# A change to a kernel

A Trainium2 kernel in Tile. Each change is traced through the code before it is run; then its result is given, and at the end why.

## The inputs

From the reference program:

~~~python
D_MODEL = 1024
BATCH = 1
SEQ = 128
DEPTH = 1
DEC_BATCH = 1
DEC_SEQ = 1024
PAST_LEN = 128
GRID_W = 64
EPS = 1e-6
D_SSD = 2 * D_MODEL
SSD_HEADDIM = 64
SSD_HEADS = D_SSD // SSD_HEADDIM
SSD_STATE = 128
SSD_GROUPS = 4
SSD_CONV = 3
SSD_CHUNK = 128
BC_W = SSD_GROUPS * SSD_STATE
CONV_CH = D_SSD + 2 * BC_W
D_SGU = D_MODEL
SGU_CHUNK = 128
SGU_GROUP_DIM = 128
SGU_GROUPS = D_SGU // SGU_GROUP_DIM
D_FF = 2816
FFN_CONV = 3
SPLIT_Z = D_SSD
SPLIT_XBC = SPLIT_Z + CONV_CH
SPLIT_DT = SPLIT_XBC + 2 * SSD_HEADS
SPLIT_U = SPLIT_DT + D_SGU
SPLIT_V = SPLIT_U + D_SGU
SPLIT_GA = SPLIT_V + D_MODEL
IN_COLS = SPLIT_GA + D_MODEL
kernel_name = "hybrid_ssd_sgu_convffn_flow_step"
_first_inputs = setup_inputs
_narrow_inputs = setup_inputs
~~~

The reference program's inputs, by name, type and shape:

~~~text
x_prompt: float32 [1, 128, 1024]
x_sample: float32 [1, 1024, 1024]
state_ssd_fwd: float32 [1, 1, 32, 64, 128]
state_ssd_bwd: float32 [1, 1, 32, 64, 128]
c: float32 [1, 1024]
c_ctx: float32 [1024]
w_mod: float32 [1, 1024, 6144]
b_mod: float32 [1, 6144]
norm_mix_pre: float32 [1, 1024]
norm_mix_post: float32 [1, 1024]
norm_ffn_pre: float32 [1, 1024]
norm_ffn_post: float32 [1, 1024]
w_in: float32 [1, 1024, 9280]
ssd_conv_w: float32 [1, 3, 3072]
ssd_conv_b: float32 [1, 3072]
ssd_a_log: float32 [1, 2, 32]
ssd_dt_bias: float32 [1, 2, 32]
ssd_d: float32 [1, 32]
ssd_norm: float32 [1, 2048]
sgu_norm_w: float32 [1, 1024]
sgu_norm_b: float32 [1, 1024]
sgu_w: float32 [1, 8, 128, 128]
sgu_b: float32 [1, 8, 128]
w_branch_ssd: float32 [1, 2048, 1024]
w_branch_sgu: float32 [1, 1024, 1024]
w_out: float32 [1, 1024, 1024]
ffn_w_up: float32 [1, 1024, 5632]
ffn_conv_w: float32 [1, 3, 3, 5632]
ffn_conv_b: float32 [1, 5632]
ffn_w_down: float32 [1, 2816, 1024]
~~~

## The kernel

This version passes the check below. Parts that the changes do not touch are left out, as marked.

~~~python
import concourse.bass as bass
import concourse.tile as tile
from concourse import mybir
F32 = mybir.dt.float32
F32R = mybir.dt.float32r
AF = mybir.ActivationFunctionType
ALU = mybir.AluOpType
AX = mybir.AxisListType
PSUM = bass.MemoryType.PSUM
DRAM = bass.MemoryType.DRAM
EPS = 1e-6
T = 1152
NL = 1024
NC = 9
NTB = 3
TB = 384
GW = T + 1
NFF = 22
P_G1, P_G2, P_BM, P_C = 0, 8, 16, 64
P_CW, P_CB, P_D, P_SN = 80, 152, 176, 192
P_DT, P_AL, P_LW, P_LB = 208, 209, 210, 218
P_PM, P_PF = 226, 234
NPAR = 242
P_FW, P_FB = 0, 396
MT_DT, MT_U, MT_B, MT_C, MT_X, MT_Z, MT_GA, MT_GB = 0, 1, 9, 13, 17, 33, 49, 57
NGATE = [1, 1, 1, 0, 1, 1, 1, 0, 1, 1, 1, 0, 1, 1, 1, 0, 0]
NACT = 4
NXM, NWM, GBUF = 4, 10, 7
LAG0 = 12
LASTK = 4
P_SCAN, P_HT, P_MOD, P_DECAY = 50, 100, 200, 200
def gcol(t):
    return t if t < NL else t + 1
def segs(t0, t1):
    out = []
    if t0 < NL:
        out.append((t0, min(t1, NL), 0))
    if t1 > NL:
        out.append((max(t0, NL), t1, 1))
    return out
class Weights:
    def __init__(self, nc, pool, plan, ahead_load=3):
        self.nc, self.pool, self.plan = nc, pool, plan
        self.raw, self.parts, self.room = {}, {}, {}
        self.nl = self.ns = self.nu = 0
        self.al = ahead_load
    def _load(self):
        src = self.plan[self.nl]
        w = self.pool.tile([128, 512], F32, tag="wr", name=f"wr{self.nl}", bufs=3)
        self.nc.sync.dma_start(w if len(src.shape) == 2 else w.rearrange("p (k m) -> p k m", m=src.shape[2]), src)
        self.raw[self.nl] = w
        self.nl += 1
    def _split(self):
        i = self.ns
        w = self.raw.pop(i)
        if i in self.room:
            hi, lo = self.room[i]()
        else:
            hi = self.pool.tile([128, 512], F32R, tag="wh", name=f"wh{i}", bufs=4)
            lo = self.pool.tile([128, 512], F32R, tag="wl", name=f"wl{i}", bufs=4)
        self.nc.scalar.copy(hi, w)
        self.nc.vector.tensor_tensor(lo, w, hi.bitcast(F32), op=ALU.subtract)
        self.parts[i] = (hi, lo)
        self.ns += 1
    def advance(self, n):
        for _ in range(n):
            if self.ns < len(self.plan):
                while self.nl <= self.ns:
                    self._load()
                self._split()
            while self.nl < min(self.ns + self.al, len(self.plan)):
                self._load()
    def take(self, n):
        out = []
        for _ in range(n):
            while self.ns <= self.nu:
                self.advance(1)
            out.append(self.parts.pop(self.nu))
            self.nu += 1
        return out
def body(tc, A, O):
    nc = tc.nc
    V, S, PE, SP, GP = nc.vector, nc.scalar, nc.tensor, nc.sync, nc.gpsimd
    RT = "right"
    def pool(name, bufs=1, **kw):
        if kw.get("space") != DRAM:
            kw["reuse_waits"] = "tile"
        cm = tc.tile_pool(name=name, bufs=bufs, **kw)
        return cm, cm.__enter__()
    def close(*cms):
        for cm in cms:
            cm.__exit__(None, None, None)
    dr_cm, dr = pool("dram", space=DRAM)
    c_cm, cp = pool("const")
    h_cm, hp = pool("hT")
    w_cm, wp = pool("w")
    acs_scr = dr.tile([16, 2, 2, NC, 128], F32, name="acs_scr")
    ysgu_scr = dr.tile([8, 128, T], F32, name="ysgu_scr")
    yssd_scr = dr.tile([16, 128, GW], F32, name="yssd_scr")
    ga_scr = dr.tile([8, 128, T], F32, name="ga_scr")
    gb_scr = dr.tile([8, 128, T], F32, name="gb_scr")
    x1_scr = dr.tile([NC, 128, 1024], F32, name="x1_scr")
    g_scr = dr.tile([NFF, 128, T], F32, name="g_scr")
    gate_scr = dr.tile([4, 1024], F32, name="gate_scr")
    par = cp.tile([128, NPAR], F32, name="par")
    SP.dma_start(par, A["par"])
    cst = cp.tile([128, 4, 128], F32, name="cst")
    SP.dma_start(cst, A["cst"])
    ident, Lo, Up, ones = (cst[:, i, :] for i in range(4))
    mhalf = cp.tile([128, 1], F32, name="mhalf")
    GP.memset(mhalf, -0.5)
    epst = cp.tile([128, 1], F32, name="epst")
    GP.memset(epst, EPS)
    ssq = cp.tile([128, T], F32, name="ssq")
    modc = cp.tile([128, 48, 2], F32, name="modc")
    gate_mts = [MT_GA + i for i in range(8)] + [MT_GB + i for i in range(8)]
    seq0 = [MT_DT, MT_B, MT_C, MT_X]
    rounds = []
    for q in range(17):
        r = []
        if q + 1 < 16:
            r.append(MT_X + q + 1)
# ... lines 123 to 131 left out
    def both(mts):
        return [A["w_in"][mt, :, 4 * i:4 * i + 4] for mt in mts for i in range(2)]
# ... lines 134 to 162 left out
    W = Weights(nc, wp, plan)
    def mod_load(tile_, b, chs=(0, 1)):
        hs = {}
        for ch in chs:
            for r in range(2):
                hs[ch, r] = tile_(f"wmod{b}{ch}{r}").rearrange("p (k m) -> p k m", k=4)
                SP.dma_start(hs[ch, r], A["w_mod"][b, ch, r])
        return hs
    class cond:
        pass
    def cond_cols(pool_):
        cond.cs = pool_.tile([128, 8, 32], F32, name="cs")
        V.memset(cond.cs, 0.0)
        S.activation(cond.cs[:, :, 0:2], par[:, P_C:P_C + 16].rearrange("p (k s) -> p k s", s=2), AF.Silu)
    def mod_block(tile_, ps, b, hs):
        chs = sorted({ch for ch, _ in hs})
        for i, ch in enumerate(chs):
            for r in range(2):
                for j in range(4):
                    PE.matmul(ps[32 * j:32 * j + 32, 256 * i:256 * i + 256], lhsT=cond.cs[:, 4 * r + j, :], rhs=hs[ch, r][:, j, :],
                              start=r == 0, stop=r == 1, tile_position=(0, 32 * j))
        n = 256 * len(chs)
        row = tile_(f"modrow{b}{chs[0]}")[:, :n]
        S.copy(row, ps[:, :n])
        return row, 4 * b + 2 * chs[0], n // 128
    def mod_cols(tile_, ps, pt, b, hs, goff=None):
        row, c0, n = mod_block(tile_, ps, b, hs)
        for i in range(n):
            PE.transpose(pt[:, 128 * i:128 * i + 128], row[:, 128 * i:128 * i + 128], ident)
        m = modc[:, c0:c0 + n, :]
        V.tensor_reduce(m, pt[:, :128 * n].rearrange("p (i j s) -> p i s j", i=n, j=4)[:, :, 0:2, :], axis=AX.X, op=ALU.add)
        V.tensor_tensor(m, m, par[:, P_BM + c0:P_BM + c0 + n].unsqueeze(2).to_broadcast([128, n, 2]), op=ALU.add)
        if goff is not None:
            o = goff + c0 % 8
            V.scalar_tensor_tensor(m, m, 1.0, par[:, o:o + n].unsqueeze(2).to_broadcast([128, n, 2]), op0=ALU.add, op1=ALU.mult)
    def mod_dot(wt, junk, cc, m):
        for s in range(2):
            V.scalar_tensor_tensor(junk if s == 0 else wt, wt, 1.0, cc[:, s, :], op0=ALU.mult, op1=ALU.mult,
                                   accum_out=modc[:, m, s:s + 1])
    def mod_finish(c0, w=None, one=0.0):
        m = modc[:, c0:c0 + 8, :]
        V.tensor_tensor(m, m, par[:, P_BM + c0:P_BM + c0 + 8].unsqueeze(2).to_broadcast([128, 8, 2]), op=ALU.add)
        if w is not None:
            V.scalar_tensor_tensor(m, m, one, par[:, w:w + 8].unsqueeze(2).to_broadcast([128, 8, 2]), op0=ALU.add, op1=ALU.mult)
    def mod_rows(ps, room, gi, c0):
        PE.transpose(ps[:16, :128], modc[:, c0:c0 + 8, :].rearrange("p k s -> p (k s)"), ident)
        row = room[:16, :128]
        S.copy(row, ps[:16, :128])
        for s in range(2):
            SP.dma_start(gate_scr[2 * gi + s:2 * gi + s + 1, :].rearrange("o (k m) -> (o k) m", m=128), row[s:16:2, :])
    hh = hp.tile([128, 8, T], F32R, tag="hh", name="hh")
    hl = hp.tile([128, 8, T], F32R, tag="hl", name="hl")
    def rstd(x, n):
        V.tensor_scalar(x, x, 1.0 / n, EPS, op0=ALU.mult, op1=ALU.add)
        GP.tensor_tensor(x, x, mhalf.to_broadcast([128, x.shape[1]]), op=ALU.pow)
    def queue_behind(later, earlier):
        tc.add_manual_dep(later.ins, earlier.ins.name,
                          mybir.DependencyInfo(mybir.DependencyClass.NoSync, mybir.DependencyReason.DATA), reason="order")
    def build_hT(f, ps, hh, hl, t0, xs, ks, seg_shift, seg_scale):
# ... lines 222 to 224 left out
        for j, k in enumerate(ks):
            for i, x in enumerate(xs):
                PE.transpose(pv[:, j, 128 * i:128 * i + 128], x[:, 128 * k:128 * k + 128], ident)
        for j, k in enumerate(ks):
            for a, b, s in segs(t0, t0 + n):
                S.activation(fv[:, j, a - t0:b - t0], pv[:, j, a - t0:b - t0], AF.Identity,
                             scale=modc[:, 8 * seg_scale + k, s:s + 1], bias=modc[:, 8 * seg_shift + k, s:s + 1])
        hi, lo = (h[:, ks[0]:ks[0] + nk, t0:t0 + n] for h in (hh, hl))
        V.tensor_copy(hi, fv)
        V.tensor_tensor(lo, fv, hi.bitcast(F32), op=ALU.subtract)
    def gemm_cm(ps, parts, kh, kl, cols, first=True, last=True):
        n = len(parts) * 4
        for k in range(n):
            wh, wl = (p.rearrange("p (k m) -> p k m", m=128)[:, k % 4, :] for p in parts[k // 4])
            xh, xl = kh[:, k, cols], kl[:, k, cols]
            PE.matmul(ps, lhsT=wh, rhs=xh, start=first and k == 0, stop=False)
            PE.matmul(ps, lhsT=wh, rhs=xl, start=False, stop=False)
            PE.matmul(ps, lhsT=wl, rhs=xh, start=False, stop=last and k == n - 1)
# ... lines 243 to 247 left out
    def tbank(name):
        return pt_.tile([128, 512], F32, tag="t", name=name)
    def gbank(name):
        return pg.tile([128, 512], F32, tag="g", name=name)
    sr_cm, spr = pool("ssdR", side=RT)
    pad = spr.tile([128, T + 3], F32, name="pad")
    V.memset(pad, 0.0)
    V.memset(ssq, 0.0)
    TD = 640
    xd = spr.tile([128, T], F32, tag="z", name="xd")[:, :TD]
# ... lines 258 to 260 left out
    rs = ap.tile([128, NC], F32, name="rs0")
    xt = [ap.tile([128, 1024], F32, tag="x", name=f"x{c}", bufs=9) for c in range(NC)]
    def mtile(name):
        if name.startswith("wmod"):
            return ap.tile([128, 1024], F32, tag="wmod", name=name, bufs=NWM)
        return ap.tile([128, 1024], F32, tag="modrow", name=name, bufs=1)
    def x_load(tb):
        for c in range(3 * tb, 3 * tb + 3):
            SP.dma_start(xt[c], A["x"][128 * c:128 * c + 128, :])
    def x_norm(tb):
        r = slice(3 * tb, 3 * tb + 3)
        for c in range(3 * tb, 3 * tb + 3):
            jk = ap.tile([128, 1024], F32, tag="xj", name=f"xj{c}", bufs=2)
            S.activation(jk, xt[c], AF.Square, accum_out=rs[:, c:c + 1])
        rstd(rs[:, r], 1024)
        for c in range(3 * tb, 3 * tb + 3):
            V.tensor_scalar(xt[c], xt[c], rs[:, c:c + 1], None, op0=ALU.mult)
    def hT0(tb, ks):
        for k in ks:
            f = ap.tile([128, TB], F32, tag="hf", name=f"hf{tb}{k}", bufs=2)
            build_hT(f, tbank(f"pht{tb}{k}"), hh, hl, TB * tb, xt[3 * tb:3 * tb + 3], [k], 0, 1)
    def pad_in(tb, ps):
        for t0, t1, s in segs(TB * tb, TB * tb + TB):
            S.copy(pad[:, gcol(t0) + 1:gcol(t0) + 1 + t1 - t0], ps[:, t0 - TB * tb:t1 - TB * tb])
    def quarter(tb, ps, part, kq):
        for k in (2 * kq, 2 * kq + 1):
            wh, wl = (p.rearrange("p (k m) -> p k m", m=128)[:, k % 4, :] for p in part)
            xh, xl = hh[:, k, TB * tb:TB * tb + TB], hl[:, k, TB * tb:TB * tb + TB]
            PE.matmul(ps, lhsT=wh, rhs=xh, start=k == 0, stop=False)
            PE.matmul(ps, lhsT=wh, rhs=xl, start=False, stop=False)
            PE.matmul(ps, lhsT=wl, rhs=xh, start=False, stop=k == 7)
    def mod_load0(kq):
        return {b: mod_load(mtile, b, (kq % 2,)) for b in (kq // 2, 2 + kq // 2)}
    def mod_cols0(kq, hs):
        for b in (kq // 2, 2 + kq // 2):
            bank = tbank(f"pm{b}{kq}")
            with tc.high_priority(offset=P_MOD):
                mod_cols(mtile, bank[:, :256], bank[:, 256:], b, hs[b], P_G1 if b >= 2 else None)
    mw = [None] * 4
    x_load(0)
    mw[0] = mod_load0(0)
    W.advance(2)
    x_load(1)
    mw[1] = mod_load0(1)
    x_load(2)
    mw[2] = mod_load0(2)
    mw[3] = mod_load0(3)
    pu = [[gbank(f"pu0{tb}")[:, :TB] for tb in range(NTB)],
          [p.tile([128, 512], F32, tag=t, name=f"pu1{t}")[:, :TB] for p, t in ((pyo, "yo"), (pyd, "yd"), (pst, "st"))]]
    parts = {}
    def start(kq, tbs):
        for tb in tbs:
            if kq == 0:
                x_norm(tb)
            with tc.high_priority(offset=P_HT):
                hT0(tb, (2 * kq, 2 * kq + 1))
            for i in range(2):
                quarter(tb, pu[i][tb], parts[kq // 2][i], kq)
            if kq == 3:
                for j in range(2):
                    lo, hi = max(TB * tb, TD * j), min(TB * tb + TB, (TD, T)[j])
                    if lo < hi:
                        r = slice(64 * j, 64 * j + 64)
                        S.activation(xd[r, lo - TD * j:hi - TD * j], pu[0][tb][r, lo - TB * tb:hi - TB * tb],
                                     AF.Identity, bias=par[r, P_DT:P_DT + 1])
                pad_in(tb, pu[1][tb])
    mod_cols0(0, mw[0])
    parts[0] = W.take(2)
    start(0, (0, 1))
    mod_cols0(1, mw[1])
    start(1, (0, 1))
    start(0, (2,))
    start(1, (2,))
    W.advance(2)
    parts[1] = W.take(2)
    mod_cols0(2, mw[2])
    mod_cols0(3, mw[3])
    start(2, range(3))
    W.advance(2)
    start(3, range(3))
    close(a_cm)
    def inproj(sink):
        parts = W.take(2)
        for tb in range(NTB):
            ps = gbank("gps")[:, :TB]
            gemm_cm(ps, parts, hh, hl, slice(TB * tb, TB * tb + TB))
            W.advance(1 if tb else 0)
            sink(tb, ps)
            yield
    pending = []
    def run_unit(u, step=None):
        gen, tails = u
        for _ in gen:
            if pending:
                pending.pop(0)()
            if step:
                step()
        while pending:
            pending.pop(0)()
        pending.extend(tails)
    k_cm, kp = pool("tok")
    nb = kp.tile([128, NC, 64], F32, name="nb")
    wst = kp.tile([128, NC, 64], F32, name="wst")
    cdk = kp.tile([128, 8, 2, 32], F32, name="cdk")
    sb_cm, spb = pool("ssdB")
    u_cm, up = pool("dt")
    lndt = up.tile([128, NC, 64], F32, name="lndt")
    def softplus():
        e = up.tile([128, TD], F32, tag="dte", name="dte")
        s2 = up.tile([128, TD], F32, name="dts2")
        pl = up.tile([128, TD], F32, name="dtp")
        S.activation(e, xd, AF.Abs)
        S.activation(e, e, AF.Exp, scale=-1.0)
        V.tensor_scalar(pl, e, 2.0, None, op0=ALU.add)
        V.reciprocal(pl, pl)
        V.tensor_tensor(e, e, pl, op=ALU.mult)
        S.activation(s2, e, AF.Square)
        V.tensor_scalar(pl, s2, 1.0 / 17, None, op0=ALU.mult)
        for n in range(7, 0, -1):
            V.scalar_tensor_tensor(pl, pl, 1.0 / (2 * n + 1), s2, op0=ALU.add, op1=ALU.mult)
        V.scalar_tensor_tensor(pl, pl, 1.0, e, op0=ALU.add, op1=ALU.mult)
        V.tensor_scalar(xd, xd, 0.0, None, op0=ALU.max)
        V.scalar_tensor_tensor(xd, pl, 2.0, xd, op0=ALU.mult, op1=ALU.add)
        acol = up.tile([128, 1], F32, name="acol")
        S.activation(acol, par[:, P_AL:P_AL + 1], AF.Exp)
        V.tensor_scalar(acol, acol, -1.0, None, op0=ALU.mult)
        V.tensor_scalar(xa, xd, acol, None, op0=ALU.mult)
    xa = up.tile([128, TD], F32, name="xa")
    dtt = up.tile([128, NC, 64], F32, name="dtt")
    adt = up.tile([128, NC, 64], F32, name="adt")
    acst = up.tile([128, NC, 64], F32, name="acst")
    tot = up.tile([128, NC, 64], F32, name="tot")
    def decays():
        for src, dst in ((xd, dtt), (xa, adt)):
            ps = tbank("pdt")
            for i in range(4):
                PE.transpose(ps[:, 128 * i:128 * i + 128], src[:, 128 * i:128 * i + 128], ident)
            pv = ps.rearrange("p (c m) -> p c m", m=128)
            S.copy(dst[:, 0:4, :], pv[:, :, 0:64])
            V.tensor_copy(dst[:, 5:9, :], pv[:, :, 64:128])
        ps = tbank("pdt4")
        for j, src in enumerate((xd, xa)):
            PE.transpose(ps[:, 128 * j:128 * j + 128], src[:, 512:640], ident)
        for j, dst in enumerate((dtt, adt)):
            V.tensor_copy(dst[:, 4, :], ps[:, 128 * j:128 * j + 64])
        for d in range(2):
            a_d = adt[:, :, 32 * d:32 * d + 32]
            for lhs, dst in (((Lo, Up)[d], acst), (ones, tot)):
                pv = tbank(f"pacs{d}")[:, :288].rearrange("p (c h) -> p c h", h=32)
                PE.matmul(pv, lhsT=lhs, rhs=a_d, start=True, stop=True)
                V.tensor_copy(dst[:, :, 32 * d:32 * d + 32], pv)
        rows = up.tile([64, NC, 128], F32, name="rows")
        for b in range(3):
            ps = tbank(f"prow{b}")
            for i in range(3):
                PE.transpose(ps[:64, 128 * i:128 * i + 128], acst[:, 3 * b + i, :], ident)
            V.tensor_copy(rows[:, 3 * b:3 * b + 3, :], ps[:64, :384].rearrange("p (c m) -> p c m", m=128))
        for d in range(2):
            for h in range(2):
                SP.dma_start(acs_scr[:, d, h], rows[32 * d + h:32 * d + 32:2, :, :])
        V.tensor_scalar(lndt, dtt, 1e-18, None, op0=ALU.max)
        S.activation(lndt, lndt, AF.Ln)
        V.tensor_tensor(nb, lndt, acst, op=ALU.subtract)
        V.tensor_tensor(wst, tot, acst, op=ALU.subtract)
        S.activation(wst, wst, AF.Exp)
        V.tensor_tensor(wst, wst, dtt, op=ALU.mult)
        S.activation(cdk[:, :, 0, :], tot[:, 0:8, 0:32], AF.Exp)
        for k in range(8):
            S.activation(cdk[:, k, 1, :], tot[:, 7 - k, 32:64], AF.Exp)
    groups, xq = {}, {}
    def silu(x, room=None):
        t = pad[:, 1:1 + x.shape[1]] if room is None else room
        S.activation(t, x, AF.Tanh)
        V.scalar_tensor_tensor(x, t, 1.0, x, op0=ALU.add, op1=ALU.mult)
        if room is None:
            GP.memset(pad[:, NL + 1:NL + 2], 0.0)
    V.tensor_scalar(par[:, P_CW:P_CB + 24], par[:, P_CW:P_CB + 24], 0.5, None, op0=ALU.mult)
    def conv_gen(dst, cch, inp=True):
        if inp:
            yield from inproj(pad_in)
        w = [par[:, P_CW + 24 * i + cch:P_CW + 24 * i + cch + 1] for i in range(3)]
        S.activation(dst, pad[:, 1:1 + GW], AF.Identity, scale=w[1], bias=par[:, P_CB + cch:P_CB + cch + 1])
        V.scalar_tensor_tensor(dst, pad[:, 0:GW], w[0], dst, op0=ALU.mult, op1=ALU.add)
        V.scalar_tensor_tensor(dst, pad[:, 2:2 + GW], w[2], dst, op0=ALU.mult, op1=ALU.add)
        silu(dst, None if inp else up.tile([128, GW], F32, name="tanh0"))
    def to_tok(src, dst, nm, b):
        ps = tbank(f"pt{nm}{b}")
        for i in range(3):
            o = gcol(384 * b + 128 * i)
            PE.transpose(ps[:, 128 * i:128 * i + 128], src[:, o:o + 128], ident)
        S.copy(dst[:, 3 * b:3 * b + 3, :], ps[:, :384].rearrange("p (c m) -> p c m", m=128))
    class spa:
        pass
    def b_unit(g, inp=True):
        BT = spb.tile([128, GW], F32, tag="BT", name=f"BT{g}")
        Bt = spb.tile([128, NC, 128], F32, tag="Btok", name=f"Btok{g}")
        groups[g] = [BT, Bt]
        return conv_gen(BT, 16 + g, inp), [lambda b=b: to_tok(BT, Bt, f"B{g}", b) for b in range(3)]
    def c_unit(g):
        CT = spb.tile([128, GW], F32, tag="CT", name=f"CT{g}", bufs=2)
        def cb(b):
            if b == 0:
                groups[g] += [CT, spa.p.tile([128, 2, NC, 128], F32, tag="CB", name=f"CB{g}")]
            BT, _, _, CB = groups[g]
            pv = tbank(f"pcb{g}{b}")[:, :384].rearrange("p (c i) -> p c i", i=128)
            for i in range(3):
                o = gcol(384 * b + 128 * i)
                PE.matmul(pv[:, i, :], lhsT=BT[:, o:o + 128], rhs=CT[:, o:o + 128], start=True, stop=True)
            for d in range(2):
                V.tensor_tensor(CB[:, d, 3 * b:3 * b + 3, :], pv, (Lo, Up)[d].unsqueeze(1).to_broadcast([128, 3, 128]), op=ALU.mult)
        return conv_gen(CT, 20 + g), [lambda b=b: cb(b) for b in range(3)]
    def x_unit(q):
        X = spb.tile([128, GW], F32, tag="X", name=f"X{q}", bufs=3)
        def tok(b):
            if b == 0:
                xq[q] = (X, spa.p.tile([128, NC, 128], F32, tag="Xtok", name=f"Xtok{q}", bufs=2))
            to_tok(X, xq[q][1], f"X{q}", b)
        return conv_gen(X, q), [lambda b=b: tok(b) for b in range(3)]
    def z_unit(q):
        X = xq[q][0]
        def gen():
            zt = spr.tile([128, T], F32, tag="z", name=f"z{q}")
            def sink(tb, ps):
                S.activation(zt[:, TB * tb:TB * tb + TB], ps, AF.Copy, scale=0.5)
            yield from inproj(sink)
            silu(zt)
            for t0, t1, s in segs(0, T):
                xs = X[:, gcol(t0):gcol(t0) + t1 - t0]
                V.tensor_tensor(xs, xs, zt[:, t0:t1], op=ALU.mult)
                S.activation(zt[:, t0:t1], xs, AF.Square)
            V.tensor_tensor(ssq, ssq, zt, op=ALU.add)
            S.activation(X, X, AF.Copy, scale=par[:, P_SN + q:P_SN + q + 1])
            SP.dma_start(yssd_scr[q], X)
        return gen(), []
    class gtp:
        pass
    def gate_unit(dst):
        def sink(tb, ps):
            o = gtp.p.tile([128, TB], F32, tag="gt", name="gt", bufs=gtp.bufs)
            S.copy(o, ps)
            SP.dma_start(dst[:, TB * tb:TB * tb + TB], o)
        return inproj(sink), []
    def unit_of(mt):
        if mt >= MT_GB:
            return gate_unit(gb_scr[mt - MT_GB])
        if mt >= MT_GA:
            return gate_unit(ga_scr[mt - MT_GA])
        if mt >= MT_Z:
            return z_unit(mt - MT_Z)
        if mt >= MT_X:
            return x_unit(mt - MT_X)
        if mt >= MT_C:
            return c_unit(mt - MT_C)
        return b_unit(mt - MT_B)
    def cc_of(s):
        return [2 * s, 2 * s + 1] if s < 4 else [8]
    Rt, EPt, Ht = {}, {}, {}
    def ssd_loads(q, s):
        cc = cc_of(s)
        n = len(cc)
        R = spa.p.tile([128, 2, 2, 2, 128], F32, tag="R", name=f"R{q}{s}", bufs=3)
        if n == 2:
            SP.dma_start(R.rearrange("p d h c i -> p (d h) (c i)"),
                         acs_scr[q, :, :, cc[0]:cc[0] + 2].rearrange("d h c i -> (d h) (c i)").unsqueeze(0).to_broadcast([128, 4, 256]))
        else:
            SP.dma_start(R[:, :, :, 0, :].rearrange("p d h i -> p (d h) i"),
                         acs_scr[q, :, :, cc[0]].rearrange("d h i -> (d h) i").unsqueeze(0).to_broadcast([128, 4, 128]))
        Rt[q, s] = R
        if s < 4:
            E = spa.p.tile([128, 2, 2, 128], F32, tag="EP", name=f"EP{q}{s}", bufs=2)
            for h in range(2):
                SP.dma_start(E[64 * h:64 * h + 64].rearrange("p d c i -> p d (c i)"),
                             acs_scr[q, :, h, cc[0]:cc[0] + 2].rearrange("d c i -> d (c i)").unsqueeze(0).to_broadcast([64, 2, 256]))
            EPt[q, s] = E
        if s == 4:
            H = spa.p.tile([128, 8, 2, 128], F32, tag="H", name=f"H{q}", bufs=2)
            SP.dma_start(H[:, 0], A["h0"][q])
            Ht[q] = H
    def ssd(q):
        g = q // 4
        _, Bt, CT, CB = groups[g]
        X, Xt = xq[q]
        Dc = par[:, P_D + q:P_D + q + 1]
        def mstage(s):
            cc = cc_of(s)
            n = len(cc)
            R = Rt[q, s]
            for d in range(2):
                for h in range(2):
                    col = 32 * d + 2 * q + h
                    for i, c in enumerate(cc):
                        r = R[:, d, h, i, :]
                        if 4 * d + 2 * h + i < NACT:
                            S.activation(r, r, AF.Identity, bias=nb[:, c, col:col + 1])
                        else:
                            V.tensor_scalar(r, r, nb[:, c, col:col + 1], 60.0, op0=ALU.add, op1=ALU.min)
            Rv = R.rearrange("p d h c i -> p (d h) c i")[:, :, :n]
            if NACT:
                V.tensor_scalar(Rv[:, :NACT // 2], Rv[:, :NACT // 2], 60.0, None, op0=ALU.min)
            S.activation(Rv, Rv, AF.Exp)
            if s < 4:
                S.activation(EPt[q, s], EPt[q, s], AF.Exp)
            for d in range(2):
                if n == 2:
                    r = R[:, d].rearrange("p h c i -> p h (c i)")
                    cb = CB[:, d, cc[0]:cc[0] + 2, :].rearrange("p c i -> p (c i)").unsqueeze(1).to_broadcast([128, 2, 256])
                else:
                    r = R[:, d, :, 0, :]
                    cb = CB[:, d, cc[0], :].unsqueeze(1).to_broadcast([128, 2, 128])
                V.tensor_tensor(r, r, cb, op=ALU.mult)
            V.tensor_tensor(R[:, 0, :, :n], R[:, 0, :, :n], R[:, 1, :, :n], op=ALU.add)
        def xw(c0, n, d, dst):
            wv = wst[:, c0:c0 + n, 32 * d + 2 * q:32 * d + 2 * q + 2].unsqueeze(3).to_broadcast([128, n, 2, 64])
            V.tensor_tensor(dst.rearrange("p c (h e) -> p c h e", h=2), Xt[:, c0:c0 + n].rearrange("p c (h e) -> p c h e", h=2),
                            wv, op=ALU.mult)
        def chain(s):
            H = Ht[q]
            ks = [2 * s, 2 * s + 1] if s < 3 else [6]
            n = len(ks)
            x0 = spa.p.tile([128, 2, 128], F32, tag="xwf", name=f"xwf{q}{s}", bufs=2)[:, :n]
            x1 = spa.p.tile([128, 2, 128], F32, tag="xwb", name=f"xwb{q}{s}", bufs=2)[:, :n]
            xw(ks[0], n, 0, x0)
            cb0 = 7 - ks[-1]
            xw(cb0, n, 1, x1)
            ps = pst.tile([128, 2, 2, 128], F32, tag="st", name=f"pst{q}{s}")
            for i, k in enumerate(ks):
                PE.matmul(ps[:, i, 0, :], lhsT=Bt[:, k, :], rhs=x0[:, i, :], start=True, stop=True)
                PE.matmul(ps[:, i, 1, :], lhsT=Bt[:, 7 - k, :], rhs=x1[:, 7 - k - cb0, :], start=True, stop=True)
            for i, k in enumerate(ks):
                cd = cdk[:, k, :, 2 * q:2 * q + 2].unsqueeze(3).to_broadcast([128, 2, 2, 64])
                V.tensor_tensor(H[:, k + 1].rearrange("p d (h e) -> p d h e", h=2), H[:, k].rearrange("p d (h e) -> p d h e", h=2),
                                cd, op=ALU.mult)
                V.tensor_tensor(H[:, k + 1], H[:, k + 1], ps[:, i], op=ALU.add)
        def ctx_state():
            x0 = spa.p.tile([128, 2, 128], F32, tag="xwf", name=f"xwc{q}", bufs=2)
            for d in range(2):
                xw(8, 1, d, x0[:, d:d + 1])
            ps = pst.tile([128, 2, 2, 128], F32, tag="st", name=f"pstc{q}")
            so = spa.p.tile([128, 2, 128], F32, tag="so", name=f"so{q}")
            for d in range(2):
                PE.matmul(ps[:, 0, d, :], lhsT=x0[:, d, :], rhs=Bt[:, 8, :], start=True, stop=True)
            S.copy(so, ps[:, 0])
            for d in range(2):
                SP.dma_start(O[2 + d][0, 0, 2 * q:2 * q + 2].rearrange("h p n -> (h p) n"), so[:, d, :])
        def main(s):
            cc = cc_of(s)
            n = len(cc)
            R = Rt.pop((q, s))
            o = gcol(128 * cc[0])
            if s < 4:
                H = Ht[q]
                yo = pyo.tile([128, 2, 2, 128], F32, tag="yo", name=f"yo{q}{s}")
                for i, c in enumerate(cc):
                    for d in range(2):
                        k = c if d == 0 else 7 - c
                        PE.matmul(yo[:, d, i, :], lhsT=H[:, k, d, :], rhs=CT[:, 128 * c:128 * c + 128], start=True, stop=True)
            yd = pyd.tile([128, 512], F32, tag="yd", name=f"yd{q}{s}")[:, :128 * n]
            for i, c in enumerate(cc):
                for h in range(2):
                    PE.matmul(yd[64 * h:64 * h + 64, 128 * i:128 * i + 128], lhsT=Xt[:, c, 64 * h:64 * h + 64],
                              rhs=R[:, 0, h, i, :], start=True, stop=True, tile_position=(0, 64 * h))
            xv = X[:, o:o + 128 * n]
            if s < 4:
                E = EPt.pop((q, s))
                V.tensor_tensor(E, E, yo, op=ALU.mult)
                V.scalar_tensor_tensor(xv, xv, Dc, E[:, 0].rearrange("p c i -> p (c i)"), op0=ALU.mult, op1=ALU.add)
                V.tensor_tensor(xv, xv, E[:, 1].rearrange("p c i -> p (c i)"), op=ALU.add)
                V.tensor_tensor(xv, xv, yd, op=ALU.add)
            else:
                V.scalar_tensor_tensor(xv, xv, Dc, yd, op0=ALU.mult, op1=ALU.add)
        def nxt(s):
            if q + 1 < 16:
                ssd_loads(q + 1, s)
        def step(*fs):
            def run():
                for f, *a in fs:
                    f(*a)
            return run
        pro = [step((mstage, 4), (chain, 0)), step((mstage, 0), (chain, 1)), step((chain, 2)), step((chain, 3))]
        outs = [step((mstage, 1), (main, 4), (ssd_loads, q, 2)), step((mstage, 2), (main, 0), (ssd_loads, q, 3), (ctx_state,)),
                step((mstage, 3), (main, 1), (nxt, 4)), step((main, 2), (nxt, 0)), step((main, 3), (nxt, 1))]
        return pro, outs
    def merge(fills, steps):
        nf = 3 * len(fills)
        st = {"k": 0, "d": 0}
        def adv():
            with tc.high_priority(offset=P_SCAN):
                steps[st["d"]]()
            st["d"] += 1
        def step():
            st["k"] += 1
            while st["d"] < len(steps) * st["k"] // nf:
                adv()
        for f in fills:
            run_unit(unit_of(f), step)
        while st["d"] < len(steps):
            adv()
    def flush():
        while pending:
            pending.pop(0)()
    run_unit(b_unit(0, False))
    with tc.high_priority(offset=P_DECAY):
        softplus()
    def decays_first():
        with tc.high_priority(offset=P_DECAY):
            decays()
# ... lines 667 to 675 left out
    after = None
# ... lines 677 to 688 left out
                def nxt_steps(i, q=q, lazy=lazy):
                    if not lazy:
                        flush()
                        lazy.extend(ssd(q + 1))
                    return lazy[0][i]()
# ... lines 694 to 701 left out
    yu_cm, yup = pool("yu")
    u_cm, up = pool("sgu")
    vtok = up.tile([128, NC, 1024], F32, name="vtok")
    wsT = up.tile([128, 8, 128], F32, name="wsT")
    sb = up.tile([128, 8, 128], F32, name="sb")
    stat = up.tile([128, NC, 2, 6], F32, name="stat")
    def bias(hb):
        ps = tbank(f"prs{hb}")
        PE.matmul(ps, lhsT=ones, rhs=wsT[:, 4 * hb:4 * hb + 4, :], start=True, stop=True)
        for g in range(4 * hb, 4 * hb + 4):
            V.scalar_tensor_tensor(sb[:, g, :], ps[:, 128 * (g % 4):128 * (g % 4) + 128], par[:, P_LB + g:P_LB + g + 1], sb[:, g, :],
                                   op0=ALU.mult, op1=ALU.add)
    vw = [yup.tile([128, 8, TB], F32R, tag=f"yu{n}", name=f"vw{n}").rearrange("p k t -> p (k t)") for n in "hl"]
    for i in v_at:
        for k in range(6):
            W.room[i + k] = lambda r=slice(512 * k, 512 * k + 512): [t[:, r] for t in vw]
    def v_tile(h, c, parts):
        ps = gbank(f"pv{h}{c}")
        t = slice(128 * c, 128 * c + 128)
        for k in range(8):
            wh, wl = parts[k]
            PE.matmul(ps, lhsT=hh[:, k, t], rhs=wh, start=k == 0, stop=False)
            PE.matmul(ps, lhsT=hl[:, k, t], rhs=wh, start=False, stop=False)
            PE.matmul(ps, lhsT=hh[:, k, t], rhs=wl, start=False, stop=k == 7)
        v = vtok[:, c, 512 * h:512 * h + 512]
        cpy = S.copy(v, ps)
        V.bn_stats(stat[:, c, h, :], v)
        return cpy
    mv = up.tile([128, NC, 2], F32, name="mv")
    rv = up.tile([128, NC], F32, name="rv")
    def layernorm(tb):
        r = slice(3 * tb, 3 * tb + 3)
        for c in range(3 * tb, 3 * tb + 3):
            V.bn_aggr(mv[:, c, :], stat[:, c])
        V.tensor_copy(rv[:, r], mv[:, r, 1])
        rstd(rv[:, r], 1)
        for c in range(3 * tb, 3 * tb + 3):
            V.tensor_scalar(vtok[:, c], vtok[:, c], mv[:, c, 0:1], rv[:, c:c + 1], op0=ALU.subtract, op1=ALU.mult)
    def u_unit(g):
        def sink(tb, ps):
            pt = tbank(f"psg{g}{tb}")
            for i in range(3):
                PE.matmul(pt[:, 128 * i:128 * i + 128], lhsT=vtok[:, 3 * tb + i, 128 * g:128 * g + 128], rhs=wsT[:, g, :],
                          start=True, stop=True)
            o = up.tile([128, TB], F32, tag="vt", name=f"sg{g}{tb}", bufs=3)
            V.scalar_tensor_tensor(o.rearrange("p (c i) -> p c i", i=128), pt[:, :TB].rearrange("p (c i) -> p c i", i=128),
                                   par[:, P_LW + g:P_LW + g + 1], sb[:, g, :].unsqueeze(1).to_broadcast([128, 3, 128]),
                                   op0=ALU.mult, op1=ALU.add)
            V.tensor_tensor(o, o, ps, op=ALU.mult)
            if tb == 0:
                S.copy(yu[0][:, g], o)
                V.tensor_tensor(yu[1][:, g], o, yu[0][:, g].bitcast(F32), op=ALU.subtract)
            else:
                SP.dma_start(ysgu_scr[g, :, TB * tb:TB * tb + TB], o)
        return inproj(sink), []
    def xm(name):
        return rp.tile([128, 1024], F32, tag="xm", name=name, bufs=NXM)
    cc = up.tile([128, 2, 1024], F32, name="cc")
    junk = rp.tile([128, 1024], F32, tag="gate", name="mjunk")
    mods = []
    def mod_load1():
        m = len(mods)
        if m < 32:
            wt = xm(f"wmt{m}")
            SP.dma_start(wt, A["w_modt"][m])
            mods.append(wt)
    def mod_step():
        m = mod_step.n
        if m < 32:
            mod_step.n += 1
            mod_dot(mods[m], junk, cc, 16 + m)
            mod_load1()
            if m % 8 == 7:
                i = m // 8
                mod_finish(16 + m - 7, (P_PM, None, P_G2, P_PF)[i], 1.0 if i == 2 else 0.0)
                if i in (0, 3):
                    mod_rows(pst.tile([128, 512], F32, tag="st", name=f"pmr{i}"),
                             up.tile([128, 128], F32, tag="mrow", name=f"mrow{i}"), i // 3, 16 + m - 7)
    mod_step.n = 0
    def loads(c):
        if c == 0:
            SP.dma_start(cc.rearrange("p s k -> p (s k)"), A["cond"].to_broadcast([128, 2048]))
        elif c == 1:
            SP.dma_start(wsT, A["sgu_w"])
            SP.dma_start(sb, A["sgu_b"].to_broadcast([128, 1024]).rearrange("p (g i) -> p g i", g=8))
        elif c < 4:
            mod_load1()
            mod_load1()
    for h in range(2):
# ... lines 791 to 793 left out
        for c in range(NC):
# ... lines 795 to 801 left out
            if h == 0 and c in (6, 7):
                bias(c - 6)
            if h and c % 3 == 2:
                layernorm(c // 3)
        W.advance(2)
    yu = [yup.tile([128, 8, TB], F32R, tag=f"yu{n}", name=f"yu{n}_0") for n in "hl"]
# ... lines 808 to 816 left out
    for tb in range(NTB):
        r = rb[:, TB * tb:TB * tb + TB]
        ps = tbank(f"pssq{tb}")
        PE.matmul(ps[:, :TB], lhsT=ones, rhs=r, start=True, stop=True)
        S.activation(r, ps[:, :TB], AF.Sqrt, scale=1.0 / 2048, bias=epst)
        V.reciprocal(r, r)
    close(st_cm, yd_cm, yo_cm, t_cm, g_cm)
    h2h = hp.tile([128, 8, T], F32R, tag="hh", name="h2h")
    h2l = hp.tile([128, 8, T], F32R, tag="hl", name="h2l")
# ... lines 826 to 828 left out
    def gbank2(name):
        return pg.tile([128, 512], F32, tag="g", name=name)
    def gate_tile(i):
        t = rp.tile([128, 1024], F32, tag="gate", name=f"gate{i}")
        SP.dma_start(t, gate_scr[i:i + 1, :].to_broadcast([128, 1024]))
        return t
    def y_load(kind, tb, k):
        r = xm(f"yr{kind}{tb}{k}")[:, :2 * TB].rearrange("p (i t) -> p i t", i=2)
        for i in range(2):
            if kind == "u":
                SP.dma_start(r[:, i, :], ysgu_scr[k + i, :, TB * tb:TB * tb + TB])
            else:
                for a, b, s in segs(TB * tb, TB * tb + TB):
                    SP.dma_start(r[:, i, a - TB * tb:b - TB * tb], yssd_scr[k + i, :, gcol(a):gcol(a) + b - a])
        return r
    def y_split(r, dst, k):
        for i in range(2):
            S.copy(dst[0][:, k + i], r[:, i])
            V.tensor_tensor(dst[1][:, k + i], r[:, i], dst[0][:, k + i].bitcast(F32), op=ALU.subtract)
    def token_rms(c, m, src, gate, x_src, name):
        a2 = rp.tile([128, 2], F32, tag="a2", name=f"{name}a2{c}", bufs=4)
# ... lines 850 to 854 left out
        r = rp.tile([128, 1], F32, tag="a1", name=f"{name}a1{c}", bufs=4)
        V.tensor_tensor(r, a2[:, 0:1], a2[:, 1:2], op=ALU.add)
        rstd(r, 1024)
        for i in range(2):
            h = slice(512 * i, 512 * i + 512)
            V.scalar_tensor_tensor(jk[:, h], src[i], r, gate[:, h], op0=ALU.mult, op1=ALU.mult)
            V.tensor_tensor(xr[:, h], xr[:, h], jk[:, h], op=ALU.add)
        return xr, jk
    gate = gate_tile(0)
    ys = [bp.tile([128, 16, TB], F32R, tag=f"ys{n}", name=f"ys{n}_0") for n in "hl"]
    for k in range(0, 16, 2):
        y_split(y_load("s", 0, k), ys, k)
    for tb in range(NTB):
# ... lines 868 to 870 left out
        def out_k(k):
            if k == 0:
                outs.extend([po.tile([128, 512], F32, tag=f"o{c}{h}", name=f"o{tb}{c}{h}") for h in range(2)] for c in range(3))
# ... lines 874 to 886 left out
        for mt in range(8):
            gt = []
            for nm, scr in (("a", ga_scr), ("b", gb_scr)):
                t = rp.tile([128, TB], F32, tag="gt", name=f"g{nm}{tb}{mt}", bufs=3)
# ... lines 891 to 909 left out
            V.tensor_tensor(gt[1], gt[1], p1, op=ALU.mult)
            V.tensor_tensor(gt[0], gt[0], gt[1], op=ALU.add)
            if mt < 7:
                mh, ml = (bp.tile([128, TB], F32R, tag=f"m{n}", name=f"m{n}{tb}{mt}", bufs=2) for n in "hl")
            else:
                mh, ml = (rp.tile([128, TB], F32R, tag="hf", name=f"m{n}{tb}{mt}", bufs=2) for n in "hl")
            if mt >= 2:
                out_k(mt - 2)
            S.copy(mh, gt[0])
            V.tensor_tensor(ml, gt[0], mh.bitcast(F32), op=ALU.subtract)
            mg[mt] = (mh, ml)
            if mt == 0 and tb:
# ... lines 922 to 924 left out
        if tb < 2:
            ys = [bp.tile([128, 16, TB], F32R, tag=f"ys{n}", name=f"ys{n}_{tb + 1}") for n in "hl"]
            yu = [yup.tile([128, 8, TB], F32R, tag=f"yu{n}", name=f"yu{n}_{tb + 1}") for n in "hl"]
# ... lines 928 to 930 left out
        def rms(c, o, m=None):
            g = gate if c < 8 else gate_tile(1)
            x1, m = token_rms(c, m, o, g, A["x"][128 * c:128 * c + 128, :], "m")
            SP.dma_start(x1_scr[c], x1)
            a1 = rp.tile([128, 1], F32, tag="a1", name=f"n{c}", bufs=4)
            S.activation(m, x1, AF.Square, accum_out=a1)
            rstd(a1, 1024)
            V.tensor_scalar(m, x1, a1, None, op0=ALU.mult)
            return m
        def hT(c, ms, ks, tag):
            f = rp.tile([128, TB], F32, tag="hf", name=f"hf{c}{ks[0]}", bufs=2)
            ps = po.tile([128, 512], F32, tag=f"o{tag // 2}{tag % 2}", name=f"pht{c}{ks[0]}")
            build_hT(f, ps, h2h, h2l, 128 * c, ms, ks, 3, 4)
        def behind(tb=tb, outs=outs):
            ms = [rms(c, outs[c - 3 * tb]) for c in range(3 * tb, 3 * tb + 3)]
            return [lambda k=k: hT(3 * tb, ms, [k], k % 6) for k in range(8)]
    close(b_cm, yu_cm)
    f_cm, fp = pool("ffn")
    fpar = fp.tile([128, 440], F32, name="fpar")
    SP.dma_start(fpar, A["fpar"])
    U = [[fp.tile([128, 18, 66], F32, name=f"U{i}{j}") for j in range(2)] for i in range(2)]
# ... lines 952 to 956 left out
    def up_gemm(kk, half, parts, tb):
        u = U[half][kk % 2]
        ps = gbank2(f"pup{kk}{half}{tb}")[:, :TB]
        gemm_cm(ps, parts, h2h, h2l, slice(TB * tb, TB * tb + TB))
        for a, b, s in segs(TB * tb, TB * tb + TB):
            src = ps[:, a - TB * tb:b - TB * tb]
            if s == 0:
                S.copy(u[:, a // 64:b // 64, 1:65], src.rearrange("p (r c) -> p r c", c=64))
            else:
                S.copy(u[:, 16, 1:66], src[:, 0:65])
                S.copy(u[:, 17, 0:65], src[:, 63:128])
    def ffn_conv(kk, half):
        fc = kk + NFF * half
        u = U[half][kk % 2]
        acc = fp.tile([128, T], F32, tag=f"acc{half}", name=f"acc{fc}", bufs=2)
        w = [fpar[:, P_FW + 44 * i + fc:P_FW + 44 * i + fc + 1] for i in range(9)]
        av = acc.rearrange("p (r c) -> p r c", c=64)
        S.activation(av, u[:, :, 1:65], AF.Identity, scale=w[4], bias=fpar[:, P_FB + fc:P_FB + fc + 1])
        for i in range(9):
            if i == 4:
# ... lines 977 to 979 left out
            tap = V.scalar_tensor_tensor(av[:, r0:r1], u[:, r0 + dy - 1:r1 + dy - 1, dx:dx + 64], w[i], av[:, r0:r1],
                                         op0=ALU.mult, op1=ALU.add)
            if i == 0 and taps:
                queue_behind(tap, taps[-1])
            taps.append(tap)
        return acc
    def down_mm(outs, k, parts, g, c):
        mh, ml = g
        cs_ = slice(128 * c, 128 * c + 128)
        for h in range(2):
            wh, wl = parts[h]
            PE.matmul(outs[c][h], lhsT=mh[:, cs_], rhs=wh, start=k == 0, stop=False)
            PE.matmul(outs[c][h], lhsT=ml[:, cs_], rhs=wh, start=False, stop=False)
            PE.matmul(outs[c][h], lhsT=mh[:, cs_], rhs=wl, start=False, stop=k == NFF - 1)
    def split_g(src, k, nm, bufs):
        mh = fp.tile([128, TB], F32R, tag="gh", name=f"gh{nm}{k}", bufs=bufs)
        ml = fp.tile([128, TB], F32R, tag="gl", name=f"gl{nm}{k}", bufs=bufs)
        S.copy(mh, src)
        V.tensor_tensor(ml, src, mh.bitcast(F32), op=ALU.subtract)
        return mh, ml
    def pair_end(kk):
        b = ffn_conv(kk, 1) if kk == 0 else None
        a = ffn_conv(kk, 0)
        b = b or ffn_conv(kk, 1)
        S.activation(a, a, AF.Gelu_apprx_tanh)
        V.tensor_tensor(a, a, b, op=ALU.mult)
        SP.dma_start(g_scr[kk, :, TB:T], a[:, TB:T])
        gl[kk] = split_g(a[:, :TB], kk, "0_", GBUF)
    def out_banks(tb):
        return [[po.tile([128, 512], F32, tag=f"o{c}{h}", name=f"fo{tb}{c}{h}") for h in range(2)] for c in range(3)]
    for kk in range(NFF):
        if kk == 0:
            ms = [rms(c, outs[c - 6], fp.tile([128, T], F32, tag=f"acc{c % 2}", name=f"m{c}", bufs=2)[:, :1024]) for c in range(6, 9)]
            order = [(0, 0), (0, 1), (1, 0)]
            for i, (j, half) in enumerate(order):
                pp = (pp if i else []) + [W.take(2)]
                for tb in range(2):
                    up_gemm(j, half, pp[i], tb)
                    k = 2 * i + tb - 1
                    if 0 <= k < 3:
                        for h in range(3):
                            hT(6 + k, [ms[k]], list(range(3 * h, min(3 * h + 3, 8))), (3 * k + h) % 6)
                if i == 0:
                    W.advance(2)
            gates = [gate_tile(2), fp.tile([128, 1024], F32, name="gate3")]
            SP.dma_start(gates[1], gate_scr[3:4, :].to_broadcast([128, 1024]))
            for j, half in ((0, 1), (0, 0), (1, 0)):
                up_gemm(j, half, pp[1 + j] if j or half else W.take(2), 2)
# ... lines 1028 to 1046 left out
    def final(outs, tb, evac):
        srcs = []
        for c in range(3):
            src, m = outs[c], None
            if evac:
# ... lines 1052 to 1055 left out
                m = fp.tile([128, 1024], F32, tag="jk", name=f"jk{tb}{c}")
# ... lines 1057 to 1066 left out
    def g_load(tb, kk):
        r = fp.tile([128, TB], F32, tag="gr", name=f"gr{tb}{kk}", bufs=3)
        SP.dma_start(r, g_scr[kk, :, TB * tb:TB * tb + TB])
        return split_g(r, kk, f"{tb}_", GBUF)
    def room(i, j):
        t = fp.tile([128, T], F32R, tag=f"acc{j % 2}", name=f"wacc{i}", bufs=2)
        return t[:, :512], t[:, 512:1024]
# ... lines 1074 to 1100 left out
    def tiles(w, nk):
        return np.ascontiguousarray(w.reshape(nk, 128, -1, 128).transpose(2, 1, 0, 3))
    def cols(v):
        return v.reshape(-1, 128).T
# ... lines 1105 to 1140 left out
_OUTS = [(1, 128, 1024), (1, 1024, 1024), (1, 1, 32, 64, 128), (1, 1, 32, 64, 128)]
def kernel(**inputs):
# ... lines 1143 to 1148 left out
    for n, v in lay.items():
        arrays[f"in_{n}"] = v
        args[n] = nc.dram_tensor(f"in_{n}", v.shape, F32, kind="ExternalInput").ap()
    outs = [nc.dram_tensor(f"out_{i}", s, F32, kind="ExternalOutput").ap() for i, s in enumerate(_OUTS)]
# ... lines 1153 to 1157 left out
~~~

## The check

Each version is built for the chip and then run in the instruction-level simulator with its race detector on. The run must end, and the outputs must be finite and agree with the reference within bounds. A version can fail by a data race, a semaphore race, a deadlock, NaN or inf, wrong values, a read of memory that it has not written, or a refusal by the build. The simulator fills memory that was never written with NaN and refuses most reads of bytes that still belong to an earlier tile. Tile gives a tile its slot at its first write; tiles of one tag take their slots in the order in which the code first writes them, while other ready work may be reordered; a deadlock over slots is found when the kernel is built.

## Change 1, to the kernel above

~~~diff
--- before.py
+++ after.py
@@ -24,7 +24,6 @@
 P_FW, P_FB = 0, 396
 MT_DT, MT_U, MT_B, MT_C, MT_X, MT_Z, MT_GA, MT_GB = 0, 1, 9, 13, 17, 33, 49, 57
 NGATE = [1, 1, 1, 0, 1, 1, 1, 0, 1, 1, 1, 0, 1, 1, 1, 0, 0]
-NACT = 4
 NXM, NWM, GBUF = 4, 10, 7
 LAG0 = 12
 LASTK = 4
@@ -361,6 +360,7 @@
     k_cm, kp = pool("tok")
     nb = kp.tile([128, NC, 64], F32, name="nb")
     wst = kp.tile([128, NC, 64], F32, name="wst")
+    top = kp.tile([128, 1], F32, name="top")
     cdk = kp.tile([128, 8, 2, 32], F32, name="cdk")
     sb_cm, spb = pool("ssdB")
     u_cm, up = pool("dt")
@@ -420,7 +420,14 @@
                 SP.dma_start(acs_scr[:, d, h], rows[32 * d + h:32 * d + 32:2, :, :])
         V.tensor_scalar(lndt, dtt, 1e-18, None, op0=ALU.max)
         S.activation(lndt, lndt, AF.Ln)
-        V.tensor_tensor(nb, lndt, acst, op=ALU.subtract)
+        V.tensor_reduce(top, lndt.rearrange("p c m -> p (c m)"), axis=AX.X, op=ALU.max)
+        tops = up.tile([128, 128], F32, name="tops")
+        V.tensor_copy(tops, top.to_broadcast([128, 128]))
+        ps = tbank("ptop")
+        PE.transpose(ps[:, :128], tops, ident)
+        V.tensor_reduce(top, ps[:, :128], axis=AX.X, op=ALU.max)
+        V.tensor_tensor(nb, acst, lndt, op=ALU.subtract)
+        V.tensor_scalar(nb, nb, top, None, op0=ALU.add)
         V.tensor_tensor(wst, tot, acst, op=ALU.subtract)
         S.activation(wst, wst, AF.Exp)
         V.tensor_tensor(wst, wst, dtt, op=ALU.mult)
@@ -550,14 +557,9 @@
                     col = 32 * d + 2 * q + h
                     for i, c in enumerate(cc):
                         r = R[:, d, h, i, :]
-                        if 4 * d + 2 * h + i < NACT:
-                            S.activation(r, r, AF.Identity, bias=nb[:, c, col:col + 1])
-                        else:
-                            V.tensor_scalar(r, r, nb[:, c, col:col + 1], 60.0, op0=ALU.add, op1=ALU.min)
+                        S.activation(r, r, AF.Relu, scale=-1.0, bias=nb[:, c, col:col + 1])
             Rv = R.rearrange("p d h c i -> p (d h) c i")[:, :, :n]
-            if NACT:
-                V.tensor_scalar(Rv[:, :NACT // 2], Rv[:, :NACT // 2], 60.0, None, op0=ALU.min)
-            S.activation(Rv, Rv, AF.Exp)
+            S.activation(Rv, Rv, AF.Exp, scale=-1.0, bias=top)
             if s < 4:
                 S.activation(EPt[q, s], EPt[q, s], AF.Exp)
             for d in range(2):
~~~

### Trace

1. Hunks in the diff's order.
   - Hunk 1 deletes the constant `NACT`.
   - Hunk 2 adds `top`, [128, 1] F32, to pool `tok` (`kp`), next to `nb`, `wst` and `cdk`.
   - Hunk 3, in `decays`, reduces `lndt` to `top`, copies `top` broadcast into a new `tops` [128, 128] in pool `dt`, transposes it into a `t` bank, reduces that bank back into `top`, and rewrites `nb` as `acst - lndt + top`.
   - Hunk 4, in `mstage`, replaces the split add/min on two engines with one ScalarE `Relu` (scale -1, bias `nb`) per slice, drops the min over half of `Rv`, and gives the `Exp` scale -1 and bias `top`.

2. Does any printed line still name `NACT`? It was read in `4 * d + 2 * h + i < NACT`, in `if NACT:` and in the slice `:NACT // 2`. All three are deleted with it, so no printed reader is left.

3. Algebra of hunk 4. Let a_i be the row loaded in R, a_j the column value from `acst`, and v = a_i - a_j + lndt_j.
   - Before: nb = lndt_j - a_j, so the result was exp(min(v, 60)).
   - After: nb = a_j - lndt_j + top, so the first activation gives relu(-a_i + a_j - lndt_j + top) = max(top - v, 0).
   - The second gives exp(-max(top - v, 0) + top) = exp(min(v, top)).
   - The sign flips in `nb`, in the Relu's scale and in the Exp's scale agree.

4. Does the lower clamp cut any wanted entry? Wanted entries are those that `CB` does not zero, through the `Lo`/`Up` multiply in `cb`.
   - The decay input is `xd` times `acol`, and `acol` is -exp(..), so each `adt` is at most zero.
   - For d = 0 the cumulative sum falls with the token, and for d = 1 it falls the other way through `(Lo, Up)[d]`. On the kept triangle a_i - a_j is at most zero, hence v <= lndt_j <= global top.
   - On the diagonal v = lndt_j, which is top at the largest element. The clamp then equals the value apart from rounding.
   - On the masked triangle v may be large. The result is held to exp(top), the largest dt, and is finite, so multiplying by zero gives zero. No inf times zero arises.

5. Is `top` truly global rather than per partition? If it were per partition, the algebra would still cancel, but the bound would cover only lndt of that partition j.
   - The first reduce reads [128, 576] and leaves one maximum per partition.
   - `V.tensor_copy(tops, top.to_broadcast([128, 128]))` makes tops[p, m] = top[p].
   - `PE.transpose(ps[:, :128], tops, ident)` gives ps[m, p] = top[p].
   - The second reduce over p gives every partition m the maximum over all p. Both readings are safe, and the value is global.

6. Is all of `lndt` written when it is reduced? `dtt` receives chunks 0 to 3 from `pv[:, :, 0:64]`, chunks 5 to 8 from `pv[:, :, 64:128]`, and chunk 4 from `pdt4`. That is 9 chunks of 64 columns. `lndt` is then a full max with 1e-18 followed by `Ln`, so it is finite, at least about -41.4.

7. Order of the in-place use of `top`: reduce writes it, copy reads it, reduce overwrites it, `tensor_scalar` reads it as a pointer scalar, and later ScalarE reads it as a bias.
   - The transpose depends on `tops`, and the second reduce depends on the bank. Tile records read-after-write and write-after-read on each tile and emits the semaphores.
   - This matters because the Trainium skill (VectorE page) warns that the engine's drain does not make a same-engine [P, 1] statistic safe as the next operation's scalar. Here the dependency is a tile dependency, not reliance on the drain, and no critical section switches tracking off.

8. Bank use. `ptop` is a tile of tag `t` like `pdt`, `pacs` and `prow`. Its first write is the transpose, and its last reader is the VectorE reduce that follows. The reduce waits on nothing that needs a later `t` bank, because `tops` is already made before the bank's first write. No slot cycle forms. Only columns 0 to 127 are written, and only those are read.

9. Operand legality.
   - `tops` and `ident` are F32 in SBUF and the PSUM output is F32.
   - VectorE takes a single PSUM input in the second reduce and writes SBUF.
   - The Relu bias is a [128, 1] column of `nb`, the same slice that Identity took. The Exp bias is `top`, [128, 1], with an immediate scale.
   - The reduces use max in fp32, so no low-precision sum occurs.
   - The name `ps` in `decays` is rebound only after the `prow` loop finished with it.

10. Table sets: the ScalarE page states that relu is filler in every set, so Relu beside Exp finds its entry.

11. Loop trips in `mstage`.
    - At s = 4, cc = [8] and n = 1: d, h in {0, 1} give four slices, each R[:, d, h, 0, :], and `Rv` covers `[:, :, :1]`. The unwritten second chunk slot is not read.
    - At s = 0, cc = [0, 1]: eight slices, all passed to ScalarE, and Exp covers the eight.
    - At s = 3, cc = [6, 7]: the same eight.
    - For q = 15, d = 1, h = 1 the column is 32 + 30 + 1 = 63, inside 64.
    - The removed min left no slice without its clamp, because Relu runs on all slices.

12. Does anything else consume `nb` with the old sign? Printed readers of `nb` are only in `mstage`. `wst` uses `tot - acst` and is untouched.

13. Precision. The added rounding is one extra add of `top` into `nb` and one back in Exp's affine. Each is of the order of an ulp of values whose size `acst` already sets, so the relative change in the exponential is close to what subtracting cumulative sums gave before.

14. Space. `tops` adds 512 bytes to `dt`.
    - While `dt` is open, with padding: const 8,096, hT 73,728, w 22,528, ssdR 9,248, tok 6,656, ssdB 32,448, making 152,704. `dt` itself holds about 31,100, making about 184,000 before `tops`.
    - In the scan, the `spa` tiles CB 9,216, Xtok 9,216, R 12,288, EP 4,096, xwf and xwb 4,096, H 16,384, so 1,024 come to 56,320, making 209,024. The gate tiles take 1,536 per buffer with `gtp.bufs` in a left-out line. Two would give 212,096, and `top` needs 32 once padded.
    - The opening of `spa` is left out, so the scan total is not final, but the growth is one small column.

15. Weighing. No fault followed from the printed lines. The riskiest new access is the Exp bias read of `top`, a tile written twice in place. Tile's tracking of `V.tensor_reduce(top, ps[:, :128], ...)` closes it, and the kept triangle's v <= lndt_j closes the values. What remains is the scan space and the builder's view of the [128, 1] reduce output. The forecast is a pass.

Verdict before the run: it passes the check (chance of passing: 88 in 100).

### Result

The version passed the check. It also gave the right result on a Trainium2 chip.

## Why change 1 passed

A near version produced NaN or inf:

~~~text
NonfiniteError: dt.float32@R04_1075_set:[[1024, 128], [1, 128]]_acted has 141 nonfinite elements, 0.860595703125%
~~~

From that version to this one:

~~~diff
--- before.py
+++ after.py
@@ -25,5 +25,4 @@
 MT_DT, MT_U, MT_B, MT_C, MT_X, MT_Z, MT_GA, MT_GB = 0, 1, 9, 13, 17, 33, 49, 57
 NGATE = [1, 1, 1, 0, 1, 1, 1, 0, 1, 1, 1, 0, 1, 1, 1, 0, 0]
-BIG = 3e38
 NXM, NWM, GBUF = 4, 10, 7
 LAG0 = 12
@@ -362,4 +361,5 @@
     nb = kp.tile([128, NC, 64], F32, name="nb")
     wst = kp.tile([128, NC, 64], F32, name="wst")
+    top = kp.tile([128, 1], F32, name="top")
     cdk = kp.tile([128, 8, 2, 32], F32, name="cdk")
     sb_cm, spb = pool("ssdB")
@@ -421,5 +421,12 @@
         V.tensor_scalar(lndt, dtt, 1e-18, None, op0=ALU.max)
         S.activation(lndt, lndt, AF.Ln)
-        V.tensor_tensor(nb, lndt, acst, op=ALU.subtract)
+        V.tensor_reduce(top, lndt.rearrange("p c m -> p (c m)"), axis=AX.X, op=ALU.max)
+        tops = up.tile([128, 128], F32, name="tops")
+        V.tensor_copy(tops, top.to_broadcast([128, 128]))
+        ps = tbank("ptop")
+        PE.transpose(ps[:, :128], tops, ident)
+        V.tensor_reduce(top, ps[:, :128], axis=AX.X, op=ALU.max)
+        V.tensor_tensor(nb, acst, lndt, op=ALU.subtract)
+        V.tensor_scalar(nb, nb, top, None, op0=ALU.add)
         V.tensor_tensor(wst, tot, acst, op=ALU.subtract)
         S.activation(wst, wst, AF.Exp)
@@ -551,5 +558,7 @@
                     for i, c in enumerate(cc):
                         r = R[:, d, h, i, :]
-                        S.activation(r, r, AF.Exp, bias=nb[:, c, col:col + 1])
+                        S.activation(r, r, AF.Relu, scale=-1.0, bias=nb[:, c, col:col + 1])
+            Rv = R.rearrange("p d h c i -> p (d h) c i")[:, :, :n]
+            S.activation(Rv, Rv, AF.Exp, scale=-1.0, bias=top)
             if s < 4:
                 S.activation(EPt[q, s], EPt[q, s], AF.Exp)
@@ -561,5 +570,5 @@
                     r = R[:, d, :, 0, :]
                     cb = CB[:, d, cc[0], :].unsqueeze(1).to_broadcast([128, 2, 128])
-                V.scalar_tensor_tensor(r, r, BIG, cb, op0=ALU.min, op1=ALU.mult)
+                V.tensor_tensor(r, r, cb, op=ALU.mult)
             V.tensor_tensor(R[:, 0, :, :n], R[:, 0, :, :n], R[:, 1, :, :n], op=ALU.add)
         def xw(c0, n, d, dst):
~~~

The exponent could most easily break on the masked triangle of each 128 by 128 block. There a_i - a_j is positive and may be large, and `CB` supplies a zero only after the exponential.

In this version `AF.Relu, scale=-1.0, bias=nb[...]` forms max(top - v, 0), with v = a_i - a_j + lndt_j. `AF.Exp, scale=-1.0, bias=top` then gives exp(min(v, top)). The exponent never exceeds the largest ln dt, so the result is finite before it meets the zero. On the kept triangle v <= lndt_j <= top, so nothing wanted is clipped beyond rounding.

The near version ran `AF.Exp, bias=nb[...]` unclamped and applied `BIG` with `ALU.min` only afterwards, in the multiply by `cb`. Its message names R04, the tile for q = 0, s = 4, after an activation: 141 of 16,384 elements, or 0.8606%, were nonfinite. Those are likely masked entries that overflowed. The late min would have turned inf into 3e38 and the mask into zero, but the checker refuses the inf where it is written. That rule comes from the message; the overflow follows from the code. The kernel before the change was protected by its min with 60.0 ahead of `Exp`.

The trace in hindsight. Step 4 decided it, with step 3's algebra: the kept entries survive the clamp and the masked ones stay finite.

Step 12 is false in "Printed readers of `nb` are only in `mstage`": `V.tensor_scalar(nb, nb, top, None, op0=ALU.add)` in `decays` also reads it, on the new sign, so its conclusion holds.

The space sums recount correctly: 152,704, 56,320 and 209,024. The scan total in step 14 rests on the left-out opening of `spa` and a guessed two gate buffers, as it says. The pass settles that the space fits and that the builder accepts the [128, 1] reduce output. The chip run adds that the result is right there.

To carry over. When a clamp around an exponential is moved or rewritten, check that the bound acts on the exponent before the exponential, for masked entries too, and that it is never below a wanted exponent. A min or a zero mask afterwards does not stop the inf that this checker reports.
